# A change to a kernel

A Trainium2 kernel in Tile. Each change is traced through the code before it is run; then its result is given, and at the end why.

## The inputs

From the reference program:

~~~python
D_MODEL = 1024
BATCH = 1
SEQ = 512
DEPTH = 2
ATTN_HEADS = 8
ATTN_KV_HEADS = 2
ATTN_HEAD_DIM = D_MODEL // ATTN_HEADS
ATTN_WIDTH = ATTN_HEADS * ATTN_HEAD_DIM
ATTN_KV_WIDTH = ATTN_KV_HEADS * ATTN_HEAD_DIM
ATTN_ROT_DIM = ATTN_HEAD_DIM // 4
IDX_HEADS = 8
IDX_DIM = 64
IDX_ROT_DIM = IDX_DIM // 4
INDEX_TOPK = 256
Q_BLOCK = 128
ROPE_THETA = 500000.0
GDN_HEADS = 8
GDN_DK = 128
GDN_DV = 128
GDN_QK_WIDTH = GDN_HEADS * GDN_DK
GDN_WIDTH = GDN_HEADS * GDN_DV
GDN_QKV_WIDTH = 2 * GDN_QK_WIDTH + GDN_WIDTH
CONV_K = 4
CHUNK = 64
N_BRANCH = 2
NORM_EPS = 1e-6
IN_SPLITS = [
    ATTN_WIDTH,
    ATTN_KV_WIDTH,
    ATTN_KV_WIDTH,
    ATTN_WIDTH,
    IDX_HEADS * IDX_DIM,
    IDX_DIM,
    IDX_HEADS,
    GDN_QKV_WIDTH,
    GDN_WIDTH,
    GDN_HEADS,
    GDN_HEADS,
    N_BRANCH * D_MODEL,
]
IN_COLS = sum(IN_SPLITS)
IN_SPLIT_IDX = [sum(IN_SPLITS[:i + 1]) for i in range(len(IN_SPLITS) - 1)]
N_MIXERS = 2
N_LAYERS_A = (DEPTH + 1) // 2
PLE_DIM = 256
def setup_inputs(seed=0):
    out = dict(first_inputs(seed))
    for name, value in second_inputs(seed + 1).items():
        if name != "x":
            out[name + "_2"] = value
    return out
def setup_inputs(seed=0):
    import zlib
    import numpy as np
    out = dict(_drawn_inputs(seed))
    spreads = {}
    factors = {'b_rgate_b_2': 43.559,
     'b_igate_b_2': 27.326,
     'b_router_group_2': 3.048,
     'b_router_expert_2': 3.177,
     'norm_ple_2': 4.115,
     'b_ple_gate_2': 31.044,
     'idx_k_gain': 2.67}
    for name, (base, spread) in spreads.items():
        noise = np.random.default_rng([zlib.crc32(name.encode()), seed]).standard_normal(out[name].shape)
        drawn = base * np.exp(spread * noise) if base else spread * noise
        out[name] = __import__('jax').numpy.asarray(drawn.astype(out[name].dtype))
    for name, factor in factors.items():
        out[name] = (out[name] * factor).astype(out[name].dtype)
    return out
~~~

## The kernel

This version passes the check below. Parts that the changes do not touch are left out, as marked.

~~~python
import math
from collections import deque
from contextlib import ExitStack
import numpy as np
import concourse.bass as bass
import concourse.tile as tile
from concourse import mybir
F32 = mybir.dt.float32
FR = mybir.dt.float32r
BF = mybir.dt.bfloat16
I32 = mybir.dt.int32
U32 = mybir.dt.uint32
U8 = mybir.dt.uint8
AF = mybir.ActivationFunctionType
OP = mybir.AluOpType
AX = mybir.AxisListType
P = 128
D = 1024
S = 512
KT = D // P
NC = S // P
IN_COLS = 9304
C_Q, C_K, C_V, C_ZA, C_QI, C_KI, C_WI = 0, 1024, 1280, 1536, 2560, 3072, 3136
C_QKV, C_ZB, C_BETA, C_A, C_GATE = 3144, 6216, 7240, 7248, 7256
HEADS, DH = 8, 128
EPS = 1e-6
THETA = 500000.0
TOPK = 128
NEG_FILL = -3.0e38
MARK = -3.4e38
N_EXP, D_EXP = 32, 512
BLK = 64
BASE = 16
LRU_ORDER = [(x[0], int(x[1:])) for x in ("u0 u1 u2 u3 g0 u4 g1 g2 u5 y0 g4 u6 g3 y1 g5 u7 y2 y3 g6 g8 y4 g7 g9 y5 g10 g12 y6 g13 g11 y7 g14 g15").split()]
AHEAD = 6
MAX_OVF = 16
N_SLOT = 2 * S
KEEP = {"tmp", "y0", "y1", "X", "bc", "nm", "nr", "nwi", "nwg", "nwq"}
SHARED = {"w", "wh", "wl"}
def dram_ap(t, offset, ap):
    return bass.AP(tensor=t.tensor, offset=t.offset + offset, ap=ap)
class Parts:
    def __init__(self, net, tags):
        self.net, self.tags, self.room = net, tags, {}
    def __call__(self, j):
        g = j // 4
        if g not in self.room:
            self.room[g] = [self.net.t([P, 4, S], tag, bufs, FR) for tag, bufs in self.tags[2 * g:2 * g + 2]]
        return [x[:, j % 4] for x in self.room[g]]
    def get(self):
        return [[self(j)[i] for j in range(KT)] for i in range(2)]
class Norm:
    def __init__(self, net, gain, tags=(("X", 4),) * 4):
        self.net, self.gain, self.parts, self.tot = net, gain, Parts(net, tags), []
    def add(self, j, x):
        net, g = self.net, self.gain[:, j:j + 1]
        h, l = self.parts(j)
        net.nc.scalar.activation(h, x, AF.Copy, scale=g)
        net.nc.vector.scalar_tensor_tensor(l, x, g, h.bitcast(F32), op0=OP.mult, op1=OP.subtract)
        net.squares(j, x, self.tot)
    def done(self):
        net = self.net
        r = net.rstd(net.sums(self.tot))
        net.x_in = self.parts.get(), r, net.spread(r)
class RowNorm(Norm):
    def add(self, j, x):
        super().add(j, x)
        if j == 0:
            self.whole = [self.net.t([P, 4, S], "pk", 2) for _ in range(2)]
        self.net.nc.scalar.activation(self.whole[j // 4][:, j % 4], x, AF.Copy, scale=self.gain[:, j:j + 1])
    def done(self):
        net = self.net
        net.x_in = self.parts.get(), net.rstd(net.sums(self.tot)), self.whole
class TwoNorms(Norm):
    def __init__(self, net, gain, gain2):
        g = net.c([P, KT], "gain12")
        net.nc.vector.tensor_mul(g, gain, gain2)
        super().__init__(net, g)
        self.first, self.tot2, self.xs = gain, [], []
    def add(self, j, x):
        super().add(j, x)
        self.net.squares(j, x, self.tot2, self.first)
        self.xs.append(x)
# ... lines 84 to 97 left out
    def __init__(self, net, gain):
        self.net, self.gain, self.tot, self.o = net, gain, [], []
    def add(self, j, x):
        net, g = self.net, self.gain[:, j:j + 1]
        xg = net.tmp()
        net.nc.scalar.activation(xg, x, AF.Copy, scale=g)
        tp = net.transpose4(lambda c: xg[:, c * P:(c + 1) * P])
        if j % 4 == 0:
            self.o.append(net.t([P, NC, S], "X", 4))
        net.nc.vector.tensor_copy(self.o[-1][:, :, (j % 4) * P:(j % 4 + 1) * P], tp.rearrange("p (c d) -> p c d", c=NC))
        net.squares(j, x, self.tot)
    def done(self):
        net = self.net
        r = net.rstd(net.sums(self.tot))
        out = net.out.rearrange("b (c p) d -> p (b c) d", p=P)
        for g, o in enumerate(self.o):
            for c in range(NC):
                if c % 2:
                    net.nc.scalar.activation(o[:, c], o[:, c], AF.Copy, scale=r[:, c:c + 1])
                else:
                    net.nc.vector.tensor_scalar(o[:, c], o[:, c], r[:, c:c + 1], None, op0=OP.mult)
                if c % 2:
                    net.nc.sync.dma_start(out[:, c - 1:c + 1, g * S:(g + 1) * S], o[:, c - 1:c + 1])
class Plain:
    def __init__(self, net):
        self.net, self.xs = net, []
    def add(self, j, x):
        self.xs.append(x)
    def done(self):
        net = self.net
        o = net.out.rearrange("b (c p) d -> p (b c) d", p=P)
        for g in range(2):
            t = net.t([P, NC, S], "w", net.nw)
            for j in range(4):
                tp = net.transpose4(lambda c: self.xs[4 * g + j][:, c * P:(c + 1) * P])
                net.nc.scalar.activation(t[:, :, j * P:(j + 1) * P], tp.rearrange("p (c d) -> p c d", c=NC), AF.Copy)
            net.nc.sync.dma_start(o[:, :, g * S:(g + 1) * S], t)
class Net:
    def __init__(self, ctx, tc, a, out):
        self.ctx, self.tc, self.nc, self.a, self.out = ctx, tc, tc.nc, a, out
        pool = lambda name, **kw: ctx.enter_context(tc.tile_pool(name=name, bufs=1, **kw))
        self.const = pool("const")
        self.keep = pool("keep")
        self.sb = self.top = None
        self.ps = pool("ps", space=bass.MemoryType.PSUM)
        self.dram = pool("dram", space=bass.MemoryType.DRAM)
        self.n = 0
        self.ahead = {}
        self.queue, self.ready, self.raw = [], [], {}
    def t(self, shape, tag, bufs=2, dt=F32):
        self.n += 1
        pool = self.keep if tag in KEEP else self.sb if tag in SHARED or self.top is None else self.top
        return pool.tile(list(shape), dt, name=f"{tag}_{self.n}", tag=tag, bufs=bufs)
    def c(self, shape, name, dt=F32):
        return self.const.tile(list(shape), dt, name=name, tag=name, bufs=1)
    def f(self, shape, name, dt=F32):
        return self.t(shape, name, 1, dt)
    def tmp(self, dt=F32):
        return self.t([P, S], "tmp", 8, dt)
    def acc(self):
        self.n += 1
        return self.ps.tile([P, S], F32, name=f"acc_{self.n}", tag="acc", bufs=3)
    def aux(self):
        self.n += 1
        return self.ps.tile([P, S], F32, name=f"aux_{self.n}", tag="aux", bufs=5)
    def parts(self, tag, bufs):
        return Parts(self, [(tag, bufs)] * 4)
# ... lines 165 to 177 left out
    def columns(self, name, rows):
        nc = self.nc
        r = self.tmp()[:, :P]
        n = 0
        for ap, cnt in rows:
            nc.sync.dma_start(r[n:n + cnt], ap)
            n += cnt
        ps = self.aux()
        nc.tensor.transpose(ps[:, :n], r[:n], self.ident[:n, :n])
        c = self.c([P, n], name)
        nc.vector.tensor_copy(c, ps[:, :n])
        return c
# ... lines 190 to 206 left out
    def param_rows(x):
        names = " ".join(f"a{i}" for i in range(len(x.shape)))
        f = x.rearrange(f"{names} -> ({names})")
        return f.rearrange("(r p) -> r p", p=P), int(f.shape[0]) // P
# ... lines 211 to 267 left out
        self.before = self.c([P, P], "before", BF)
        v.tensor_scalar(self.before, jp, 0.0, None, op0=OP.is_gt)
# ... lines 270 to 273 left out
    def rope_tables(self):
# ... lines 275 to 298 left out
        TWO_PI = 2.0 * math.pi
# ... lines 300 to 302 left out
        MAGIC = 12582912.0
        def wrapped(dst, src):
            k = self.tmp()[:src.shape[0]]
            v.tensor_scalar(k, src, 1.0 / TWO_PI, MAGIC, op0=OP.mult, op1=OP.add)
            v.tensor_scalar(k, k, -MAGIC, None, op0=OP.add)
            v.scalar_tensor_tensor(dst, k, -c1, src, op0=OP.mult, op1=OP.add)
            v.scalar_tensor_tensor(dst, k, -c2, dst, op0=OP.mult, op1=OP.add)
            v.scalar_tensor_tensor(dst, k, -c3, dst, op0=OP.mult, op1=OP.add)
            v.tensor_scalar(dst, dst, math.pi - 1e-6, -(math.pi - 1e-6), op0=OP.min, op1=OP.max)
        def late():
            p2, p3 = self.tmp(I32)[:32], self.tmp()[:32]
            nc.sync.dma_start(p2, dram_ap(a["positions"], 0, [[0, 32], [1, S]]))
            v.tensor_copy(p3, p2)
            return table(32, 0, "ra", p3)
# ... lines 317 to 348 left out
    def split(self, h, l, x):
        self.nc.scalar.activation(h, x, AF.Copy)
        self.nc.vector.tensor_sub(l, x, h.bitcast(F32))
    def transpose4(self, src):
        ps = self.aux()
        for c in range(NC):
            self.nc.tensor.transpose(ps[:, c * P:(c + 1) * P], src(c), self.ident)
        return ps
    def rstd(self, m, scale=None):
        v = self.nc.vector
        e = self.t([P, NC], "nm", 4)
        if scale is None:
            v.tensor_scalar(e, m, 1.0 / D, EPS, op0=OP.mult, op1=OP.add)
        else:
            v.scalar_tensor_tensor(e, m, 1.0 / D, scale, op0=OP.mult, op1=OP.mult)
            v.tensor_scalar(e, e, EPS, None, op0=OP.add)
        r = self.t([P, NC], "nr", 6)
        self.rsqrt(r, e, NC)
        return r
    def spread(self, r):
        ps = self.aux()
        for c in range(NC):
            self.nc.tensor.matmul(ps[:, c * P:(c + 1) * P], r[:, c:c + 1].to_broadcast([P, P]), self.ident,
                                  start=True, stop=True)
        bc = self.t([P, S], "bc", 3)
        self.nc.scalar.activation(bc, ps, AF.Copy)
        return bc
    def sums(self, tiles):
        ps = self.aux()
        for c in range(NC):
            for i, t in enumerate(tiles):
                self.nc.tensor.matmul(ps[:, c:c + 1], t[:, c * P:(c + 1) * P], self.ones, start=(i == 0),
                                      stop=(i == len(tiles) - 1))
        return ps[:, 0:NC]
# ... lines 383 to 395 left out
    def wraw(self, src, row, col, n=256, kt=KT):
        w = self.t([P, 2048], "w", self.nw)
        w = w[:, :kt * n].rearrange("p (k n) -> p k n", k=kt)
        self.nc.sync.dma_start(w, dram_ap(src, col, [[row, P], [row * P, kt], [1, n]]))
        return w
    def wsplit(self, w):
        kt, n = w.shape[1], w.shape[2]
        bufs = 4 if self.wide else 3
        r = lambda x: x[:, :kt * n].rearrange("p (k n) -> p k n", k=kt)
        h = r(self.t([P, 1024], "wh", bufs, FR))
        l = r(self.t([P, 1024], "wl", bufs, FR))
        self.split(h, l, w)
        return h, l
    def wparts(self, w):
        for j in range(0, w.shape[2], P):
            yield self.wsplit(w[:, :, j:j + P])
    def small_weights(self, l):
        w_in = self.a["w_in"][l]
        w = self.t([P, 2048], "w", self.nw).rearrange("p (k n) -> p k n", k=KT)
        for half in range(2):
            self.nc.sync.dma_start(w[:, :, P + 64 * half:P + 64 * half + 64],
                                   dram_ap(w_in, C_KI, [[IN_COLS, P], [IN_COLS * P, KT], [1, 64]]))
        for dst, col in ((0, C_BETA), (8, C_A), (16, C_WI)):
            self.nc.sync.dma_start(w[:, :, dst:dst + 8], dram_ap(w_in, col, [[IN_COLS, P], [IN_COLS * P, KT], [1, 8]]))
        return self.wsplit(w[:, :, P:2 * P]), w[:, :, 0:24]
    def mm3(self, ps, wh, wl, xh, xl):
        kt = len(xh)
        mm = self.nc.tensor.matmul
        for k in range(kt):
            mm(ps, wh[:, k], xh[k], start=(k == 0), stop=False)
            mm(ps, wh[:, k], xl[k], start=False, stop=False)
            mm(ps, wl[:, k], xh[k], start=False, stop=(k == kt - 1))
    def plan(self, *products):
        for src, row, col, n, *kt in products:
            first = col % 256 if n == P else 0
            for j in range(first, first + n, P):
                self.queue.append((src, row, col - first + j // 256 * 256, j % 256, kt[0] if kt else KT))
    def fetch(self, depth):
        while self.queue and len(self.ready) < depth:
            src, row, col, k, kt = self.queue.pop(0)
            pair = src.tensor.name, src.offset, col
            if kt == 4:
                w = self.t([P, S], "bc", 3).rearrange("p (k n) -> p k n", k=kt)
                self.nc.sync.dma_start(w, dram_ap(src, col + k, [[row, P], [row * P, kt], [1, P]]))
                self.ready.append((pair[:2] + (col + k,), self.wsplit(w)))
                continue
            if pair in self.raw:
                w = self.raw.pop(pair)
            else:
                w = self.raw[pair] = self.wraw(src, row, col, 256, kt)
            self.ready.append((pair[:2] + (col + k,), self.wsplit(w[:, :, k:k + P])))
    def take(self, src, col):
        self.fetch(1)
        key, parts = self.ready.pop(0)
        assert key == (src.tensor.name, src.offset, col)
        return parts
    def dense(self, src, row, col, n, x):
        for j in range(0, n, P):
            wh, wl = self.take(src, col + j)
            ps = self.acc()
            self.mm3(ps, wh, wl, *x)
            self.fetch(2)
            yield j // P, ps
    def rope(self, x, dst, n, tabs, perm):
        v = self.nc.vector
        cs, sn = tabs
        sh = self.tmp()
        v.stream_shuffle(sh[:n], x[:n], perm)
        v.tensor_mul(sh[:n], sh[:n], sn[:n])
        tmp = self.tmp()
        v.tensor_mul(tmp[:n], x[:n], cs[:n])
        v.tensor_add(dst[:n], tmp[:n], sh[:n])
    def first_layer(self, l, xs, nxt, then):
# ... lines 469 to 472 left out
        pair = lambda p: [(w_in, IN_COLS, C_QKV + c + 256 * p, 256) for c in (1024, 0, 2048)]
# ... lines 474 to 478 left out
        xd = self.dram.tile([KT, P, S], F32, name=f"xd{l}", tag=f"xd{l}", bufs=1)
        wk, ws = self.ahead.pop(l, None) or self.small_weights(l)
# ... lines 481 to 500 left out
        ps = self.acc()[:24]
        self.mm3(ps, *self.wsplit(ws), *X)
        sm = self.tmp()
        act.activation(sm[:24], ps, AF.Copy)
# ... lines 505 to 529 left out
        G = self.t([P, HEADS, NC], "G", 1)
# ... lines 531 to 535 left out
        gd = self.dram.tile([32, P], F32, name=f"gd{l}", tag=f"gd{l}", bufs=1)
# ... lines 537 to 545 left out
        for b in range(1, NC):
            W = P * (b + 1)
# ... lines 548 to 561 left out
        def selection():
            for b in range(1, NC):
                arr = sel[b]
                for _ in range(TOPK // 8):
                    m8 = self.t([P, 8], "m8", 4)
                    v.max(m8, arr)
                    v.match_replace(arr, m8, arr, MARK)
                    yield
                v.tensor_scalar(arr, arr, MARK, -1.0, op0=OP.is_equal, op1=OP.add)
        filler = selection()
        yd = self.dram.tile([HEADS, P, S], F32, name=f"yd{l}", tag=f"yd{l}", bufs=1)
        n = HEADS // 2
        steps = [{} for _ in range(n)]
        zd = self.dram.tile([HEADS, P, S], F32, name=f"zd{l}", tag=f"zd{l}", bufs=1)
        def gates(h0):
            for j, z in self.gated(w_in, C_ZA, C_GATE, [h0]):
                if z is not None:
                    nc.sync.dma_start(zd[j], z)
                yield
# ... lines 581 to 599 left out
        def behind():
            for p in range(n + 1):
                if p < n:
                    yield from self.gdn_dense(steps[p], l, p, w_in, beta, eG, gd)
                    yield "dense"
                if p > 1:
                    yield from self.gdn_out(steps[p - 2], l, w_in, yd)
                for h0 in early[p]:
                    yield from gates(h0)
                if p == n:
                    yield from keys()
                yield "done"
        side = behind()
        while next(side) != "done":
            pass
        for p in range(n):
            inverse = self.gdn_inverse(steps[p], G)
            ready = False
            def more(k):
                nonlocal ready
                for _ in range(k):
                    if not ready:
                        ready = next(side) == "done"
                    if p > 1:
                        next(filler, None)
            for k in (0, 0, 0, 0, 4, 1, 1, 1, 1, 1):
                next(inverse)
                more(k)
            for _ in inverse:
                more(1)
            for _ in self.gdn_scan(steps[p]):
                more(1)
            while not ready:
                more(1)
        for _ in filler:
# ... lines 635 to 652 left out
        if l == 0:
            self.moe_constants()
        filler = self.gated(w_in, C_ZA, C_GATE, [h0 for h0 in range(0, HEADS, 2) if h0 not in first])
        zs = {}
        def fill():
            j, z = next(filler, (0, None))
            if z is not None:
                zs[j] = z
        scale = DH ** -0.5
        mh, ml = [], []
        def scores(h0, b):
            g = h0 // 4
            W = P * (b + 1)
# ... lines 666 to 701 left out
        def values(h0, b, pts):
# ... lines 703 to 705 left out
            for k0, nk, (ph, pl) in pts:
                for k in range(nk):
                    vs, ps = slice((k0 + k) * P, (k0 + k + 1) * P), slice(k * 256, (k + 1) * 256)
                    for i, (x, y) in enumerate(((vh, ph), (vh, pl), (vl, ph))):
                        pe.matmul(op[:, 0:256], x[:, vs], y[:, ps], start=(k0 + k + i == 0),
                                  stop=(k0 + k == b and i == 2))
            act.activation(ys[g][:, h0 % 4:h0 % 4 + 2, b * P:(b + 1) * P],
                           op[:, 0:256].rearrange("p (h q) -> p h q", h=2), AF.Copy)
# ... lines 714 to 746 left out
    def mixed(self, j):
        tag, bufs = (("dm", 2), ("dt", 4), ("dt", 4), ("ty", 8), ("ty", 8), ("ty", 8), ("ty", 8), ("cp", 2))[j]
        return [self.t([P, S + 3 if tag == "cp" else S], tag, bufs, FR)[:, 0:S] for _ in range(2)]
    def gated(self, w_in, cz, cg, tiles=range(0, 8, 2)):
        nc = self.nc
# ... lines 752 to 762 left out
            for j, ps in self.dense(w_in, IN_COLS, cg + j0 * P, 256, X):
                t = self.tmp()
                nc.vector.tensor_mul(t, ps, bc)
                nc.scalar.activation(t, t, AF.Tanh, scale=0.5)
                nc.vector.scalar_tensor_tensor(zs[j], t, 1.0, zs[j], op0=OP.add, op1=OP.mult)
                yield j0 + j, zs[j]
    def softplus(self, out, x, n):
        v, act = self.nc.vector, self.nc.scalar
        sh = [P, n]
        f = lambda y: y.rearrange("p h c -> p (h c)") if len(y.shape) == 3 else y
        o, x = f(out), f(x)
        u = self.t(sh, f"spu{n}", 1)
        act.activation(u, x, AF.Abs)
        act.activation(u, u, AF.Exp, scale=-1.0)
        d = self.t(sh, f"spd{n}", 1)
        v.tensor_scalar(d, u, 2.0, None, op0=OP.add)
        v.reciprocal(d, d)
        v.tensor_mul(u, u, d)
        z = u
        v.tensor_mul(d, z, z)
        q = self.t(sh, f"spq{n}", 1)
        v.tensor_scalar(q, d, 2.0 / 17, 2.0 / 15, op0=OP.mult, op1=OP.add)
        for k in (13, 11, 9, 7, 5, 3, 1):
            v.tensor_mul(q, q, d)
            v.tensor_scalar(q, q, 2.0 / k, None, op0=OP.add)
        v.tensor_mul(q, q, z)
        v.scalar_tensor_tensor(o, x, 0.0, q, op0=OP.max, op1=OP.add)
    def conv(self, ps, taps, left, right, bias=None, out=None):
        nc = self.nc
        n = len(taps)
        cp = self.t([P, D], "yb", 2) if self.wide else self.t([P, S + 3], "cp", 2)
        if left:
            nc.gpsimd.memset(cp[:, 0:left], 0.0)
        if right:
            nc.gpsimd.memset(cp[:, left + S:left + S + right], 0.0)
        if isinstance(ps, tuple):
            nc.vector.tensor_mul(cp[:, left:left + S], *ps)
        else:
            nc.scalar.activation(cp[:, left:left + S], ps, AF.Copy)
        cv = self.tmp() if out is None else out
        if bias is None:
            nc.scalar.activation(cv, cp[:, 0:S], AF.Copy, scale=taps[0])
        else:
            nc.scalar.activation(cv, cp[:, 0:S], AF.Identity, scale=taps[0], bias=bias)
        for i in range(1, n):
            nc.vector.scalar_tensor_tensor(cv, cp[:, i:i + S], taps[i], cv, op0=OP.mult, op1=OP.add)
        return cv
    def gdn_dense(self, s, l, p, w_in, beta, eG, gd):
        nc = self.nc
        v, act, pe = nc.vector, nc.scalar, nc.tensor
        X, _, bc = self.x_in
        if p % 2:
            y0, y1 = (self.t([P, 4, S], f"y{i}", 1) for i in range(2))
            qk = [y0[:, 2 * i:2 * i + 2].rearrange("p a (b c t) -> p (a b) c t", b=2, c=2) for i in range(2)]
            kn, vn = [y1[:, i] for i in range(2)], [y1[:, 2 + i] for i in range(2)]
        else:
            qk = [self.t([P, NC, 2, P], f"qk{i}", 1) for i in range(2)]
            kn, vn = [[self.t([P, S], n, 2) for _ in range(2)] for n in ("kn", "vn")]
        sv = self.t([P, 2, 2, NC], "ssqv", 2)
        r4 = lambda x: x.rearrange("p (c t) -> p c t", c=NC)
        for which, name in ((0, "k"), (1, "q"), (2, "v")):
            base = C_QKV + {"q": 0, "k": 1024, "v": 2048}[name] + 256 * p
            tile0 = {"q": 0, "k": 8, "v": 16}[name] + 2 * p
            for j, ps in self.dense(w_in, IN_COLS, base, 256, X):
                taps = [self.w_conv[l][:, 24 * i + tile0 + j:24 * i + tile0 + j + 1] for i in range(4)]
                cv = self.conv((ps, bc), taps, 3, 0)
                th = self.tmp()
                act.activation(th, cv, AF.Tanh, scale=0.5)
                if name == "v":
                    dst = self.tmp()
                    v.scalar_tensor_tensor(dst, th, 1.0, cv, op0=OP.add, op1=OP.mult)
                    tp = self.transpose4(lambda c: dst[:, c * P:(c + 1) * P])
                    act.activation(vn[j], tp, AF.Copy)
                else:
                    v.scalar_tensor_tensor(qk[j][:, :, which, :], r4(th), 1.0, r4(cv), op0=OP.add, op1=OP.mult)
                    if name == "k":
                        tp = self.transpose4(lambda c: qk[j][:, c, which, :])
                        act.activation(kn[j], tp, AF.Copy)
                        for c in range(NC):
                            jk = self.t([P, P], "jk", 1)
                            act.activation(jk, kn[j][:, c * P:(c + 1) * P], AF.Square, accum_out=sv[:, 0, j, c:c + 1])
                        v.tensor_scalar(sv[:, 0, j], sv[:, 0, j], 4 * EPS, None, op0=OP.add)
                    else:
                        sq = self.tmp()
                        act.activation(r4(sq), qk[j][:, :, which, :], AF.Square)
                        v.tensor_scalar(sv[:, 1, j], self.sums([sq]), 4 * EPS, None, op0=OP.add)
                yield
        rn = self.t([P, 2, 2, NC], "rn", 2)
        self.rsqrt(rn.rearrange("p a b c -> p (a b c)"), sv.rearrange("p a b c -> p (a b c)"), 16)
        hs = slice(2 * p, 2 * p + 2)
        cA = self.t([P, 2, NC], "cA", 2)
        v.tensor_mul(cA, rn[:, 0], rn[:, 0])
        v.scalar_tensor_tensor(cA, cA, -1.0, beta[:, hs], op0=OP.mult, op1=OP.mult)
        cS = self.t([P, 2, NC], "cS", 2)
        v.tensor_mul(cS, cA, eG[:, hs])
        vs = self.t([P, 2, NC], "vs", 2)
        v.scalar_tensor_tensor(vs, rn[:, 0], 0.5, beta[:, hs], op0=OP.mult, op1=OP.mult)
        rq = self.t([P, 2, NC], "rq", 2)
        v.tensor_scalar(rq, rn[:, 1], DH ** -0.5, None, op0=OP.mult)
        eq = self.t([P, 2, NC], "eq", 2)
        v.tensor_mul(eq, rq, eG[:, hs])
        gb = [self.t([P, S], "gb", 2) for _ in range(2)]
        for i in range(2):
            nc.sync.dma_start(gb[i], dram_ap(gd, (2 * p + i) * S, [[0, P], [1, S]]))
        s.update(gb=gb, p=p, qk=qk, KD=[r4(x) for x in kn], VB=[r4(x) for x in vn], cA=cA, cS=cS, vs=vs, rq=rq, eq=eq)
    def gdn_inverse(self, s, G):
        nc = self.nc
        v, act, pe, pool = nc.vector, nc.scalar, nc.tensor, nc.gpsimd
        r4 = lambda x: x.rearrange("p (c t) -> p c t", c=NC)
        b4 = lambda x: x.unsqueeze(1).to_broadcast([P, NC, P])
        s["U"], s["PT"], s["EL"] = U, PT, EL = [], [], []
        NA, Y = [], []
# ... lines 875 to 931 left out
        T = []
# ... lines 933 to 960 left out
        H = P // 2
# ... lines 962 to 1018 left out
    def gdn_out(self, s, l, w_in, yd):
# ... lines 1020 to 1022 left out
        for _, z in self.gated(w_in, C_ZB, C_GATE + D, [2 * p]):
            if z is not None:
                zb.append(z)
            yield
        for i in range(2):
            o = s["oN"][i]
            nc.gpsimd.tensor_mul(o, o, s["orr"][:, i].unsqueeze(2).to_broadcast([P, NC, P]))
            tp = self.transpose4(lambda c: o[:, c])
            nc.vector.scalar_tensor_tensor(zb[i], tp, self.gdn_g[:, l:l + 1], zb[i], op0=OP.mult, op1=OP.mult)
            nc.sync.dma_start(yd[2 * p + i], zb[i])
    def short_conv(self, xs, nxt, then):
# ... lines 1034 to 1036 left out
        w = a["w_in_a_2"][0]
        self.plan(*[(w, 3 * D, c * D + 256 * q, 256) for q in range(4) for c in range(3)], (a["w_out_a_2"][0], D, 0, D))
        bc2 = self.t([P, S], "bc", 3)
        v.tensor_mul(bc2, bc, bc)
        ms = self.parts("w", self.nw)
        for j0 in range(0, KT, 2):
# ... lines 1043 to 1048 left out
            for j, ps in self.dense(w, 3 * D, 2 * D + j0 * P, 256, X):
                taps = [self.w_conv_a[:, 8 * i + j0 + j:8 * i + j0 + j + 1] for i in range(3)]
                cv = self.conv((ct[j], ps), taps, 1, 1)
                v.tensor_mul(cv, bt[j], cv)
                self.split(*ms(j0 + j), cv)
        self.out_proj(xs, ms.get(), a["w_out_a_2"][0], nxt, then)
    def out_proj(self, xs, ms, w, nxt, then):
        for j, ps in self.dense(w, D, 0, D, ms):
            if j == 5:
                then()
            self.nc.vector.tensor_add(xs[j], xs[j], ps)
            nxt.add(j, xs[j])
    def lru_gate(self, n):
        half, d, gate, ct = n // 8, n // 4 % 2, n // 2 % 2, n % 2
        src = self.a["w_rgate_b_2" if gate == 0 else "w_igate_b_2"][0, d]
        return half, d, gate, ct, dram_ap(src, half * 512 * 256, [[1, 1]])
    def plan_lru(self):
        w = self.a["w_in_b_2"][0]
        for kind, n in LRU_ORDER:
            if kind == "g":
                *_, ct, src = self.lru_gate(n)
                self.plan((src, 256, ct * P, P, 4))
            else:
                self.plan((w, 2 * D, (D if kind == "u" else 0) + n * P, P))
        self.plan((self.a["w_out_b_2"][0], D, 0, D))
    def rg_lru(self, xs):
        nc, a = self.nc, self.a
# ... lines 1076 to 1087 left out
        def u_branch(j):
            ps = next(self.dense(w, 2 * D, D + j * P, P, X))[1]
            taps = [self.w_conv_b[:, 8 * i + j:8 * i + j + 1] for i in range(4)]
            self.split(*us(j), self.conv((ps, bc), taps, 2, 1, self.conv_bias[:, j:j + 1]))
        def y_branch(j):
            ps = next(self.dense(w, 2 * D, j * P, P, X))[1]
            y, q = self.tmp(), self.tmp()
            v.tensor_mul(y, ps, bc)
            act.activation(q, y, AF.Square, scale=math.sqrt(0.044715))
            v.scalar_tensor_tensor(q, q, 1.0, y, op0=OP.add, op1=OP.mult)
            act.activation(q, q, AF.Tanh, scale=math.sqrt(2.0 / math.pi))
            gs.append(self.t([P, S], f"lg{j}", 1))
            v.scalar_tensor_tensor(gs[j], q, 1.0, y, op0=OP.add, op1=OP.mult)
        gs, highs = [], {}
        rooms = {}
        def low(j):
            key, shape, tag, bufs = (j // 2, [P, 2, S], "yb", 2) if j < 4 else (4, [P, 4, S], "X", 4)
            if key not in rooms:
                rooms[key] = self.t(shape, tag, bufs, FR)
            return rooms[key][:, j % shape[1]]
        gate_rooms = {}
        for kind, n in LRU_ORDER:
# ... lines 1110 to 1120 left out
            for nb in range(2):
# ... lines 1122 to 1138 left out
                u = self.tmp()
                nc.gpsimd.tensor_add(u, *[x.bitcast(F32) for x in us(j)])
                v.scalar_tensor_tensor(t2[:, q], tr[q], 1.0, t2[:, q], op0=OP.add, op1=OP.mult)
                v.scalar_tensor_tensor(ti, ti, 1.0, u, op0=OP.add, op1=OP.mult)
# ... lines 1143 to 1152 left out
    def route_weights(self, i):
        w = self.t([P, 1024], "wh", 4, FR)[:, 0:KT * 72].rearrange("p (k n) -> p k n", k=KT)
        self.split(w[:, :, 0:36], w[:, :, 36:72], self.wrt[i])
        self.ahead["route"] = w
        self.fold36 = self.t([P, 36], "fold36", 1)
        self.nc.vector.tensor_add(self.fold36, self.ident[:, 0:36], self.ident[:, 36:72])
    def route(self, i):
# ... lines 1160 to 1176 left out
        def r(*shape, dt=F32):
            n[0] += 1
            return self.t([P] + list(shape), f"rt{n[0]}", 1, dt)
# ... lines 1180 to 1185 left out
        def top1(l, k):
            mx, key, km, oh = r(NC), r(NC, k), r(NC), r(NC, k)
            v.tensor_reduce(mx, l, axis=AX.X, op=OP.max)
            v.tensor_tensor(key, l, b3(mx, k), op=OP.is_equal)
            v.tensor_tensor(key, key, row(self.prio[:, 8 - k:], k), op=OP.mult)
            v.tensor_reduce(km, key, axis=AX.X, op=OP.max)
            v.tensor_tensor(oh, key, b3(km, k), op=OP.is_equal)
            return mx, oh
# ... lines 1194 to 1219 left out
        E = r(2, NC, 32)
# ... lines 1221 to 1232 left out
        for k in range(2):
            R = self.tmp(FR).rearrange("p (c b s) -> p c b s", c=NC, b=2)
            v.tensor_tensor(R, rnk[:, k * NC:(k + 1) * NC].unsqueeze(2).unsqueeze(3).to_broadcast([P, NC, 2, BLK]),
                            self.slot1.unsqueeze(1).unsqueeze(1).to_broadcast([P, NC, 2, BLK]), op=OP.is_equal)
            for c in range(NC):
                pe.matmul(mps, R[:, c].rearrange("p b s -> p (b s)"), idk[:, k, c], start=(k + c == 0),
                          stop=(k == 1 and c == NC - 1))
        tk = self.t([P, N_EXP // 2], "tk", 1, I32)
        tk2 = self.t([P, N_EXP], "tk2", 1, I32)
        self.tokens(tk2, mps)
        for b in range(2):
            v.tensor_copy(tk[b * BLK:(b + 1) * BLK], tk2[b * BLK:(b + 1) * BLK, b::2])
        mp = self.t([BLK, N_EXP], "mp", 1, I32)
        self.slots(mp, mps[:BLK])
        def weights():
            def softsum(l, mx, k):
                e, s_ = r(NC, k), r(NC)
                v.tensor_tensor(e, l, b3(mx, k), op=OP.subtract)
                act.activation(e, e, AF.Exp)
                v.tensor_reduce(s_, e, axis=AX.X, op=OP.add)
                v.reciprocal(s_, s_)
                return s_
            pg = softsum(lg, mg, 4)
            p1 = softsum(ls, m1, 8)
            p2, den = r(NC), r(NC)
            v.tensor_sub(p2, m2, m1)
            act.activation(p2, p2, AF.Exp)
            v.tensor_mul(p2, p2, p1)
            v.tensor_add(den, p1, p2)
            v.reciprocal(den, den)
            v.tensor_mul(den, den, pg)
            wt = r(2, NC)
            v.tensor_mul(wt[:, 0], p1, den)
            v.tensor_mul(wt[:, 1], p2, den)
            return wt
        def further():
            cnt, nov, nst, df = r(32), r(32), r(32), r(32)
            v.tensor_copy(cnt, rk[:, 128:160])
            v.tensor_scalar(nov, cnt, float(BLK), None, op0=OP.is_gt)
            for k in range(2, S // BLK):
                v.scalar_tensor_tensor(nov, cnt, float(k * BLK), nov, op0=OP.is_gt, op1=OP.add)
            v.tensor_tensor_scan(nst, self.one32, nov, 0.0, OP.mult, OP.add)
            v.tensor_sub(df, nst, nov)
            v.tensor_scalar(df, df, float(BLK), None, op0=OP.mult)
            place, past = r(2 * NC), r(2 * NC)
            v.tensor_tensor(f1(t2), f1(E), over_c(df), op=OP.mult)
            v.tensor_reduce(place, f1(t2), axis=AX.X, op=OP.add)
            v.scalar_tensor_tensor(place, rnk, float(-BLK), place, op0=OP.add, op1=OP.add)
            v.tensor_scalar(past, rnk, float(BLK), None, op0=OP.is_gt)
            v.tensor_mul(place, place, past)
            t5, bx = self.tmp().rearrange("p (b e) -> p b e", b=MAX_OVF), r(MAX_OVF)
            v.tensor_tensor(t5, self.io32[:, 0:MAX_OVF].unsqueeze(2).to_broadcast([P, MAX_OVF, 32]),
                            nst.unsqueeze(1).to_broadcast([P, MAX_OVF, 32]), op=OP.is_ge)
            v.tensor_reduce(bx, t5, axis=AX.X, op=OP.add)
            more = r(1 + MAX_OVF, dt=I32)
            v.tensor_copy(more[:, 0:1], nst[:, 31:32])
            v.tensor_scalar(more[:, 1:], bx, float(N_EXP - 1), None, op0=OP.min)
            return place, more
        return table, tk, mp, further, weights
    def tokens(self, tk, ps):
        v = self.nc.vector
        v.tensor_scalar(tk, ps, -1.0, 0.0, op0=OP.add, op1=OP.max)
        v.tensor_scalar(tk, tk, 1, None, op0=OP.logical_shift_right)
    def slots(self, mp, ps):
        v = self.nc.vector
        em = self.t([BLK, N_EXP], "em", 1)[:, :ps.shape[1]]
        v.tensor_scalar(em, ps, 0.0, float(1 << 20), op0=OP.is_equal, op1=OP.mult)
        v.scalar_tensor_tensor(mp, ps, -1.0, em, op0=OP.add, op1=OP.add)
    def rows(self, i, gx, rstd):
        nc = self.nc
        table = self.dram.tile([S, D], F32, name=f"xr{i}", tag=f"xr{i}", bufs=1)
        for c in range(NC):
            o = self.t([P, D], "xg", 2)
            for half in range(2):
                tp = self.transposed(lambda j: gx[half][:, j], c)
                ov = o.rearrange("t (q h p) -> t h p q", q=8, h=2)[:, half]
                tv = tp.rearrange("t (p q) -> t p q", q=8)
                nc.scalar.activation(ov, tv, AF.Copy, scale=rstd[:, c:c + 1])
            nc.gpsimd.dma_start(table[c * P:(c + 1) * P], o)
        return table
    def transposed(self, x, c):
        tp = self.aux()
        for j in range(4):
            self.nc.tensor.transpose(tp[:, j * P:(j + 1) * P], x(j)[:, c * P:(c + 1) * P], self.ident)
        return tp
    def gather(self, table, idx, m):
        nc = self.nc
        v, act, pe = nc.vector, nc.scalar, nc.tensor
        xg = self.t([P, D], "xg", 2)
        nc.gpsimd.indirect_dma_start(out=xg[:m], out_offset=None, in_=table[:, :],
                                     in_offset=bass.IndirectOffsetOnAxis(ap=idx, axis=0),
                                     bounds_check=S - 1, oob_is_err=False)
# ... lines 1325 to 1339 left out
    def apart(self, ins, first):
        if not first:
            self.group = []
        for o in self.group:
            self.tc.declare_no_dep(ins.ins, o.ins, reason="different rows")
        self.group.append(ins)
    def weights(self, i, e, k, part=None):
        src = self.a[("w_exp_gate_2", "w_exp_up_2", "w_exp_down_2")[k // 2]][i]
        n, first = (4, 0) if part is None else (2, 2 * part)
        w = self.t([P, n * S], *(("w", self.nw) if part is None else ("wo", 1)))
        first += k % 2 * 4
        if k < 4:
            at, ap = first * S, [[D * D_EXP // P, P], [1, n * S]]
        else:
            at, ap = first // 2 * P * D, [[D, P], [P * D, n // 2], [1, D]]
        self.load = self.nc.sync.dma_start(w if k < 4 else w.rearrange("p (f n) -> p f n", n=D), bass.AP(
            tensor=src.tensor, offset=src.offset + e * (D * D_EXP) + at, ap=ap))
        return w.rearrange("p (q n) -> p q n", n=S)
    def cut(self, w, room=1):
        m = w.shape[1]
        if room:
            h, l = [self.t([P, 1024], tag, 4, FR).rearrange("p (q n) -> p q n", n=S) for tag in ("wh", "wl")]
        else:
            x = self.t([P, 4, S], "X", 4, FR)
            h, l = x[:, 0:2], x[:, 2:4]
        self.split(h[:, :m], l[:, :m], w)
        return h, l
    def inner(self, ps, x, k, h, l, also):
        pe = self.nc.tensor
        pk, xf = x
        for q in range(h.shape[1]):
            pe.matmul(ps, pk[:, k + q], h[:, q], start=(k + q == 0), stop=False)
            if also is not None:
                pe.matmul(ps[0:BLK], xf, also, start=False, stop=False, skip_group_check=True)
            pe.matmul(ps, pk[:, k + q], l[:, q], start=False, stop=also is not None)
    def middle(self, gu):
        nc = self.nc
# ... lines 1377 to 1388 left out
        self.split(hk[:, :, 0:BLK], hk[:, :, BLK:P], hv)
        return hk, hv
    def outer(self, pss, hid, k, h, l, also):
        pe = self.nc.tensor
        hk, hv = hid
        for c in range(2):
            pe.matmul(pss[c], hk[:, k], h[:, c], start=(k == 0), stop=False)
        if also is not None:
            for c in range(2):
                pe.matmul(pss[c][0:BLK], hv[:, 3], also[:, c], start=False, stop=False, skip_group_check=True)
        for c in range(2):
            pe.matmul(pss[c], hk[:, k], l[:, c], start=False, stop=also is not None)
    def finish(self, pss, room, mp, ym):
        nc = self.nc
        y = self.t([P, D], "yb", 2)[:BLK]
        for half, ps in enumerate(pss):
            yl = room()[:BLK]
            nc.scalar.activation(yl, ps[BLK:P], AF.Copy)
            nc.vector.tensor_add(y[:, half * S:(half + 1) * S], ps[0:BLK], yl)
        return nc.gpsimd.indirect_dma_start(out=ym[:, :], out_offset=bass.IndirectOffsetOnAxis(ap=mp, axis=0),
                                            in_=y, in_offset=None, bounds_check=N_SLOT - 1, oob_is_err=False)
    def pin(self):
        block = self.tc.nc.cur_bb
        if block is not self.pinned[0]:
            self.pinned = [block, None, {}]
        traced = block.bb.instructions
        _, last, at = self.pinned
        start = 0 if last is None else next(k for k in reversed(range(len(traced))) if traced[k] is last) + 1
        for x in traced[start:]:
            if x.engine in self.compute:
                if x.engine in at and last is not None:
                    self.tc.add_manual_dep(x, at[x.engine], mybir.DependencyInfo(
                        mybir.DependencyClass.NoSync, mybir.DependencyReason.DATA), reason="pinned")
                at[x.engine] = x.name
        self.pinned[1] = traced[-1]
    def moe(self, i, xs, nxt):
        nc, a = self.nc, self.a
        v, act, pe = nc.vector, nc.scalar, nc.tensor
        self.compute = [nc.tensor.engine, nc.vector.engine, nc.scalar.engine]
        ym = self.dram.tile([N_SLOT, D], F32, name=f"ym{i}", tag=f"ym{i}", bufs=1)
        table, tk, mp, further, weights = self.route(i)
        pair = lambda q: self.gather(table, tk[:, q:q + 1], P)
        g = pair(0)
        next(g)
        place, more = further()
        ws = {}
        for k in range(2):
            ws[0, k] = self.weights(i, 0, k)
        cb = self.t([P, 1], "cb", 1)
        v.memset(cb, 0.0)
        with self.tc.issue_after(self.load.ins):
            extra = nc.values_load(more[0:1, 0:1], min_val=0, max_val=MAX_OVF)
        with self.tc.For_i(0, extra, 1) as b:
            eo = nc.sync.value_load(more[0:1, bass.ds(b + 1, 1)], min_val=0, max_val=N_EXP - 1)
            sl = self.t([P, BLK], "sl", 1)
            v.tensor_scalar(sl, self.slot1, cb, None, op0=OP.add)
            v.tensor_scalar(cb, cb, float(BLK), None, op0=OP.add)
            bc = lambda x: x.unsqueeze(1).to_broadcast([P, NC, BLK])
            mps = self.aux()[:BLK, 0:1]
            for k in range(2):
                sk = self.t([P, S], "bc", 3).rearrange("p (c s) -> p c s", c=2 * NC)[:, 0:NC]
                v.tensor_tensor(sk, place[:, k * NC:(k + 1) * NC].unsqueeze(2).to_broadcast([P, NC, BLK]), bc(sl),
                                op=OP.is_equal)
                for c in range(NC):
                    pe.matmul(mps, sk[:, c], self.ids[:, k * NC + c:k * NC + c + 1], start=(k + c == 0),
                              stop=(k == 1 and c == NC - 1))
            mc, tc = self.t([BLK, 1], "mc", 1, I32), self.t([BLK, 1], "tc", 1, I32)
            self.slots(mc, mps)
            self.tokens(tc, mps)
            go = self.gather(table, tc, BLK)
            next(go)
            self.overflow(i, eo, next(go)[0], mc, ym)
        self.tc.no_sync_barrier()
        wt = self.experts(i, ws, [next(g)], pair, mp, ym, weights)
        self.plan((a["w_ple_gate_2"][i], D, 0, D))
        self.fetch(1)
        pp = self.ple_products(i)
        for g in range(2):
            mg = [self.t([P, 2, 2, S], "X", 4) for _ in range(2)]
            for c in range(NC):
                yc = mg[c // 2][:, c % 2]
                nc.sync.dma_start(yc, ym.rearrange("(c p k) d -> c p k d", p=P, k=2)[c][:, :, g * S:(g + 1) * S])
                act.activation(yc[:, 0], yc[:, 0], AF.Copy, scale=wt[:, 0, c:c + 1])
                v.scalar_tensor_tensor(yc[:, 0], yc[:, 1], wt[:, 1, c:c + 1], yc[:, 0], op0=OP.mult, op1=OP.add)
            for j in range(4):
                tp = self.transpose4(lambda c: mg[c // 2][:, c % 2, 0, j * P:(j + 1) * P])
                v.tensor_add(xs[4 * g + j], xs[4 * g + j], tp)
                nxt.add(4 * g + j, xs[4 * g + j])
        return pp
    def overflow(self, i, e, x, mp, ym):
        room = lambda: self.t([P, S], "bc", 3)
        gu = []
        for up in range(2):
            ps = self.acc()
            for k in range(0, KT, 2):
                w = self.weights(i, e, 2 * up + k // 4, k // 2 % 2)
                m = 1 if k == KT - 2 else 2
                h, l = self.cut(w[:, 0:m])
                self.inner(ps, x, k, h[:, :m], l[:, :m], w[:, 1] if m == 1 else None)
            gu.append(room())
            self.nc.scalar.activation(gu[up], ps, AF.Copy)
        hid = self.middle(gu)
        pss = [self.acc() for _ in range(2)]
        for k in (0, 1):
            self.outer(pss, hid, k, *self.cut(self.weights(i, e, 4, k)), None)
        w = self.weights(i, e, 5, 1)
        for c in range(2):
            self.nc.tensor.matmul(pss[c][0:BLK], hid[1][:, 3], w[:, c], start=False, stop=False, skip_group_check=True)
        h, l = self.cut(self.weights(i, e, 5, 0))
        for c in range(2):
            for part in (h, l):
                self.nc.tensor.matmul(pss[c], hid[0][:, 2], part[:, c], start=False, stop=part is l)
        self.finish(pss, room, mp, ym)
    def experts(self, i, ws, xs2, pair, mp, ym, weights):
        nc = self.nc
        act = nc.scalar
        units = []
        for e in range(N_EXP + 1):
            if e < N_EXP:
                units += [(e, k, part) for k in range(4) for part in range(2)]
            if e:
                units += [(e - 1, 4, 0), (e - 1, 4, 1), (e - 1, 5, 0)]
        ready = deque()
        acc, gu, hid, g = {}, {}, {}, None
        self.pinned = [None, None, {}]
        for n in range(len(units) + AHEAD):
            if n < len(units):
                e, k, part = units[n]
                if part == 0 and (e, k) not in ws:
                    ws[e, k] = self.weights(i, e, k)
                w = ws[e, k]
                m = 1 if k in (1, 3) and part else 2
                also = w[:, 3] if m == 1 else w[:, 2:4] if k == 5 else None
                h, l = self.cut(w[:, 2 * part:2 * part + m], n // 4 % 2)
                ready.append((h[:, :m], l[:, :m], also))
            self.pin()
            if n < AHEAD:
                continue
            e, k, part = units[n - AHEAD]
            if k < 4:
                if (k, part) == (0, 0) and e % 2 == 0 and e + 2 < N_EXP:
                    g = pair(e // 2 + 1)
                    next(g)
                if (k % 2, part) == (0, 0):
                    acc[e] = self.acc()
                self.inner(acc[e], xs2[e // 2][e % 2], 4 * (k % 2) + 2 * part, *ready.popleft())
                if (k % 2, part) == (1, 1):
                    gu.setdefault(e, []).append(self.tmp())
                    act.activation(gu[e][-1], acc[e], AF.Copy)
                if (k, part) == (0, 1) and e:
                    hid[e - 1] = self.middle(gu.pop(e - 1))
                if (k, part) == (2, 1) and e % 2 and e + 1 < N_EXP:
                    xs2.append(next(g))
                if (e, k, part) == (2, 2, 0):
                    wt = weights()
            else:
                r = k % 2 * 2 + part
                if e == N_EXP - 1 and r == 0:
                    hid[e] = self.middle(gu.pop(e))
                if r == 0:
                    acc[e, "y"] = [self.acc() for _ in range(2)]
                self.outer(acc[e, "y"], hid[e], r, *ready.popleft())
                if r == 2:
                    self.apart(self.finish(acc.pop((e, "y")), self.tmp, mp[:, e:e + 1], ym), e)
            self.pin()
        return wt
    def ple_products(self, i):
        nc, a = self.nc, self.a
        pr = self.t([P, D], "xg", 2).rearrange("p (c d) -> p c d", c=NC)
        nc.sync.dma_start(pr, a["p_2"][i, 0].rearrange("(c p) d -> p c d", p=P))
        w = self.wraw(a["w_ple_2"][i], D, 0, D, 2)
        hl = self.t([P, 4, S], "pk", 2, FR)
        for k in range(2):
            tp = self.transpose4(lambda c: pr[:, c, k * P:(k + 1) * P])
            self.split(hl[:, k], hl[:, 2 + k], tp)
        pp = []
        for j0 in range(0, KT, 4):
            p4 = self.t([P, 4, S], "w", self.nw)
            wh, wl = self.wsplit(w[:, :, j0 * P:(j0 + 4) * P])
            for j in range(4):
                ps = self.acc()
                cs = slice(j * P, (j + 1) * P)
                self.mm3(ps, wh[:, :, cs], wl[:, :, cs], (hl[:, 0], hl[:, 1]), (hl[:, 2], hl[:, 3]))
                nc.scalar.activation(p4[:, j], ps, AF.Copy, scale=0.5)
                pp.append(p4[:, j])
        return pp
    def ple(self, i, xs, pp, nxt, then):
        nc, a = self.nc, self.a
        v, act = nc.vector, nc.scalar
        X, _, bc = self.x_in
        for j, ps in self.dense(a["w_ple_gate_2"][i], D, 0, D, X):
            if j == 5:
                then()
# ... lines 1582 to 1584 left out
            act.activation(t, t, AF.Tanh, scale=0.5, bias=self.hb_ple[:, col:col + 1])
            v.scalar_tensor_tensor(t, t, 1.0, pp[j], op0=OP.add, op1=OP.mult)
            v.tensor_add(xs[j], xs[j], t)
            nxt.add(j, xs[j])
    def phase(self, name, nw, wide):
        self.sub = ExitStack()
        self.nw, self.wide = nw, wide
        self.sb = self.sub.enter_context(self.tc.tile_pool(name=name, bufs=1, reuse_waits="tile"))
        return self.sub
    def part(self, name):
        s = ExitStack()
        self.top = s.enter_context(self.tc.tile_pool(name=name, bufs=1, reuse_waits="tile"))
        return s
    def moe_constants(self):
        nc, a = self.nc, self.a
        v, pool = nc.vector, nc.gpsimd
        self.rb, self.wrt = [], []
        for i in range(2):
# ... lines 1603 to 1621 left out
    def load_x(self, nxt):
        nc = self.nc
        xs = self.xtiles()
        xr = self.a["x"].rearrange("b (c p) (g d) -> g p (b c) d", p=P, g=4)
        x2 = [self.t([P, 4 * S], "w", self.nw).rearrange("p (g c d) -> p g c d", g=2, c=NC) for _ in range(2)]
        for g in range(4):
            nc.sync.dma_start(x2[g // 2][:, g % 2], xr[g])
        for j in range(KT):
            ps = self.transpose4(lambda c: x2[j // 4][:, j // 2 % 2, c, (j % 2) * P:(j % 2 + 1) * P])
            nxt.add(j, ps)
            nc.vector.tensor_copy(xs[j], ps)
        return xs
    def xtiles(self):
        self.xt = y = [self.t([P, 4, S], f"y{g}", 1) for g in range(2)]
        return [y[j // 4][:, j % 4] for j in range(KT)]
def build(tc, a, out, stop=None):
    with ExitStack() as ctx:
# ... lines 1639 to 1651 left out
                def then():
                    if stop == f"f{l}":
                        pass
                    elif l == 0:
                        n.ahead[1] = n.small_weights(1)
# ... lines 1657 to 1660 left out
        with n.phase("second", 6, True):
            for i in range(2):
                plain = lambda s, gain, **kw: Plain(n) if stop == f"{s}{i}" else Norm(n, gain, **kw)
                part = "moe"
                if i:
                    with n.part("lru"):
                        ms = n.rg_lru(xs)
                with n.part(f"moe{i}"):
                    nxt = Plain(n) if stop == f"m{i}" else RowNorm(n, n.g_ffn[i])
                    then = lambda: n.route_weights(i)
# ... lines 1671 to 1677 left out
                    nxt = plain("e", n.g_ple[i], tags=(("pk", 2), ("pk", 2), ("w", 6), ("w", 6)))
                    pp = n.moe(i, xs, nxt)
                    nxt.done()
                    if stop == f"e{i}":
                        return
                    nxt = Plain(n) if stop == f"p{i}" else LastNorm(n, n.g_final2) if i else Norm(n, n.g_mix[1])
                    n.ple(i, xs, pp, nxt, n.plan_lru if i == 0 and stop != "p0" else lambda: None)
                    nxt.done()
                    if stop == f"p{i}":
                        return
_INS = ['x', 'positions', 'norm_gain', 'w_in', 'conv_w', 'a_log', 'dt_bias', 'gdn_norm_gain', 'idx_k_gain', 'w_out',
        'final_gain', 'p_2', 'norm_mix_2', 'w_in_a_2', 'conv_a_2', 'w_out_a_2', 'w_in_b_2', 'conv_b_2',
        'conv_bias_b_2', 'w_rgate_b_2', 'b_rgate_b_2', 'w_igate_b_2', 'b_igate_b_2', 'lam_b_2', 'w_out_b_2',
        'norm_ffn_2', 'w_router_group_2', 'b_router_group_2', 'w_router_expert_2', 'b_router_expert_2',
        'w_exp_gate_2', 'w_exp_up_2', 'w_exp_down_2', 'norm_ple_2', 'w_ple_2', 'w_ple_gate_2', 'b_ple_gate_2',
        'norm_final_2']
_OUTS = [((1, 512, 1024), 'float32')]
def kernel(**inputs):
# ... lines 1696 to 1699 left out
    for name in _INS:
        x = np.ascontiguousarray(inputs[name])
        arrays[f"in_{name}_dram"] = x
        aps[name] = nc.dram_tensor(f"in_{name}_dram", x.shape, mybir.dt.from_np(x.dtype), kind="ExternalInput").ap()
    outs = [nc.dram_tensor(f"out_{i}_dram", shape, mybir.dt.from_np(np.dtype(dtype)), kind="ExternalOutput").ap()
# ... lines 1705 to 1710 left out
~~~

## The check

Each version is built for the chip and then run in the instruction-level simulator with its race detector on. The run must end, and the outputs must be finite and agree with the reference within bounds. A version can fail by a data race, a semaphore race, a deadlock, NaN or inf, wrong values, a read of memory that it has not written, or a refusal by the build. The simulator fills memory that was never written with NaN and refuses most reads of bytes that still belong to an earlier tile. Tile gives a tile its slot at its first write; tiles of one tag take their slots in the order in which the code first writes them, while other ready work may be reordered; a deadlock over slots is found when the kernel is built.

## Change 1, to the kernel above

~~~diff
--- before.py
+++ after.py
@@ -1431,11 +1431,12 @@
         g = pair(0)
         next(g)
         place, more = further()
-        ws = {}
-        for k in range(2):
-            ws[0, k] = self.weights(i, 0, k)
         cb = self.t([P, 1], "cb", 1)
         v.memset(cb, 0.0)
+        wt = self.experts(i, {}, [next(g)], pair, mp, ym, weights)
+        self.plan((a["w_ple_gate_2"][i], D, 0, D))
+        self.fetch(1)
+        pp = self.ple_products(i)
         with self.tc.issue_after(self.load.ins):
             extra = nc.values_load(more[0:1, 0:1], min_val=0, max_val=MAX_OVF)
         with self.tc.For_i(0, extra, 1) as b:
@@ -1459,10 +1460,6 @@
             next(go)
             self.overflow(i, eo, next(go)[0], mc, ym)
         self.tc.no_sync_barrier()
-        wt = self.experts(i, ws, [next(g)], pair, mp, ym, weights)
-        self.plan((a["w_ple_gate_2"][i], D, 0, D))
-        self.fetch(1)
-        pp = self.ple_products(i)
         for g in range(2):
             mg = [self.t([P, 2, 2, S], "X", 4) for _ in range(2)]
             for c in range(NC):
~~~

### Trace

1. Hunks.
 - Hunk 1 drops `ws = {}` and the two preloads `self.weights(i, 0, k)` (tag "w", two of 6). It puts `experts(i, {}, [next(g)], ...)`, `plan`, `fetch(1)` and `ple_products` before `values_load` and the `For_i`. Tags touched include "w", "wh", "wl", "X", "pk", "xg", "tmp", "acc", "aux", and DRAM `ym`.
 - Hunk 2 removes the same four lines after `no_sync_barrier()`.

2. Names. `self.load` was set by the removed preloads; who sets it now? `experts` finds `(e, k) not in ws` at n=0 and calls `self.weights`, which assigns `self.load`. The last assignment is for e=31, k=5. It is traced in the same block before `with self.tc.issue_after(self.load.ins)`, so the edge points backwards. `g` is still the generator at `next(g)`; `for g in range(2)` comes later. `wt` and `pp` are bound before the merge loop. The local `tc` made in the loop does not shadow `self.tc`.

3. Rows of `ym`. Expert blocks scatter ranks within the first 64 of each expert; `slots` sends empty places to about 1<<20, beyond `N_SLOT - 1`, and `oob_is_err=False` skips them. The loop adds 64 to `cb` before the next trip and matches `place`, which `past` makes nonzero only for rank > 64. Does either order overwrite the other's row? No: the two rank sets are disjoint, and the merge reads `ym` after both. With extra=0 every rank is at most 64 and the experts fill all 1024 rows.

4. Ordering on `ym`. `apart` declares independence only within `self.group`, reset at e=0; the loop's `finish` result never enters it. The loop scatter therefore keeps its tracked write-after-write dependency on the expert scatters, and the `sync.dma_start(yc, ym...)` reads keep theirs. Can a zero-trip loop lose the wait on the 32 scatters? Tile generates all semaphores, and values set before a dynamic loop must be covered outside its body. The original likewise carried a gather and two weight loads over this loop. No printed line removes an edge here.

5. Tiles live across the loop. `more`, `place` and the tiles of `weights()` come from `r`, whose tag `rt{n}` is unique with one buffer, so nothing takes their bytes. `cb` has its own tag and its memset precedes the loop. `table`, `self.slot1` and `self.ids` are not rewritten. The two `p4` tiles (2 × 8 KiB) and `raw` hold three of six "w" slots. Does the body need "w"? `overflow` always passes `part` as 0 or 1, so it takes tag "wo". No "w" demand.

6. "wh"/"wl". `fetch(1)` leaves one pair in `self.ready` over the loop. The body makes 8 cuts for gate/up and 3 for down. Each pair is consumed by its matmuls before the next cut is needed, so one live pair suffices and three slots remain of four. Strict rotation would stick on the held slot, but slots come from a free pool. This closes as feasible.

7. Other tags in the body. "bc" (3): the `sk` tiles are read before the `gu` rooms are written; `ple_products` uses no "bc". "xg" (2): formerly `pair(0)` was held across the loop; now it is consumed earlier, and `pr` is released after its transposes. "pk" (2): `hl` is finished by `mm3`. Part of `gather` and `middle` is left out; their callers' lifetimes get no longer. PSUM: `ple_products` evacuates each `acc` into `p4`; the body peaks at two.

8. `pin`. The block is now the one holding `route` and `further`. At the first call `last` is None, so the scan records only `at` and adds no edge. Later calls find `last` in the same list; each edge runs from a later traced instruction to an earlier one. Could the chain starve the unpinned earlier work? Tiles of one tag are first written in code order, so a pinned cut cannot take a slot before an earlier tile of that tag. In code order the "X", "wh" and "w" demands fit: `route` has finished with its X parts and wh tile, and six units ahead equal the old pipeline without preloads. No cycle forms.

9. Removed preloads. They only issued early; units (0,0) and (0,1) load inside `experts` with the same address expression. Pool space depends on tags and bufs, none of which changed. The arithmetic per row is unchanged, so the values are too.

10. Weighing. The riskiest new access is the merge read of `ym` across a loop that may run zero times, closed by tracked dependencies with only pairs of different experts' scatters exempted. Next is the "wh" pair held across the body, closed by the three free slots. No fault is met, so the forecast is a pass. The remaining doubt lies in loop bookkeeping and omitted lines.

Verdict before the run: it passes the check (chance of passing: 77 in 100).

### Result

The version deadlocked.

~~~text
DeadlockException: Deadlock detected!
Tile wh_4423_19151 (needed by I-19083, BassTileLoopBlock from kernel.py::1442) is waiting for a slot of tag 'wh' of pool 'second' (bufs=4); only 1 of that tag's slots is held (by wh_4388_18972), but this control-flow block can't start until as many are free as its body uses.
If the tiles on a line above must be live at the same time, raise bufs= for their tag or give some of them another tag.
  line 1703, in kernel: with tile.TileContext(nc) as tc:
~~~

## Trying a fix

The message says that the loop block `I-19083` of line 1442 wants tag `wh` of pool `second`, where one of four slots is held by `wh_4388_18972`, and that the block cannot start until as many are free as its body uses. `overflow` makes eight cuts for gate and up and three for down, each with `room=1`, so the body uses all four `wh` and all four `wl` slots. Change 1 put `self.fetch(1)` before the `For_i`; its `wsplit` pair stays in `self.ready` until `ple`, which follows the loop. Three free slots never become four. With the loop's body and the buffer counts as they are, the repair must leave both tags empty at the loop's entry. Issuing the fetch after the barrier does so; `plan` only queues, and the two pairs of `ple_products` are used up by `mm3` before the loop.

~~~diff
--- before.py
+++ after.py
@@ -1436,5 +1436,4 @@
         wt = self.experts(i, {}, [next(g)], pair, mp, ym, weights)
         self.plan((a["w_ple_gate_2"][i], D, 0, D))
-        self.fetch(1)
         pp = self.ple_products(i)
         with self.tc.issue_after(self.load.ins):
@@ -1461,4 +1460,5 @@
             self.overflow(i, eo, next(go)[0], mc, ym)
         self.tc.no_sync_barrier()
+        self.fetch(1)
         for g in range(2):
             mg = [self.t([P, 2, 2, S], "X", 4) for _ in range(2)]
~~~

No `wh` or `wl` tile outlives the loop's entry, so the block can take four of each. The two `p4` tiles still hold "w" slots there, but the body takes "wo" instead. After the loop, "w" holds two `p4` tiles, one raw tile and two of the norm: five of six. The experts and the products stay ahead of the loop. What remains is another tag held into the block through left-out lines, or lost ordering on `ym` over a loop of no trips. Chance of passing: 82 in 100.

The patched version passed the check.

The pass shows that `experts` and `ple_products` can stay ahead of the loop once only `self.fetch(1)` moves behind `self.tc.no_sync_barrier()`; the patched version was not run on a chip. For the check, the patch cures the fault. It gives up one part of the change: the issue of the `w_ple_gate_2` load and split before the loop. Its two hunks are one move. Both tags, `wh` and `wl`, are freed by it.

## Why change 1 failed

For `wh`, whose held tile the body does not use, the message gives the deciding rule: a control-flow block "can't start until as many are free as its body uses". A slot whose last reader cannot run before the block, as here behind `self.tc.no_sync_barrier()`, is then never released, because those readers wait for the block and the block waits for the slot. Before the change, the fetch stood after `self.tc.no_sync_barrier()`, so no `wh` or `wl` pair waited over the loop.

On a chip. The build stops while the instructions are being ordered, so no program exists and nothing reaches a chip.

The trace in hindsight. Step 6 went wrong. It found the held pair and counted the 11 cuts correctly, then closed with "one live pair suffices and three slots remain of four" and "slots come from a free pool". It assumed without checking that a dynamic loop draws its slots one by one as straight-line code does, whereas the loop is scheduled as one block that needs its body's `wh` and `wl` slots free at the start.

The printed code offered the comparison: `cut` asks for tag `wh` with 4 buffers inside `For_i`, and `fetch` appends to `self.ready` a tile of the same tag and pool that nothing in the loop pops.

Step 8's "No cycle forms" can stand only for the pinned chain that it examined; it tested tag order and not the block's entry. Step 10 repeats the error by calling the pair closed. The check in step 5, that the body takes no "w" slot, was the right form of question: the patched version passed with the two `p4` tiles still held over the loop.

To carry over. When a change moves work ahead of a dynamic loop or another control-flow block, list every tile that stays live across the block and, for each tag whose held tiles the body does not itself use (as here `wh` and `wl`, unlike `cb`), compare the free slots with the number of slots the body uses as a whole (at most the tag's `bufs`), not with the number live at any moment inside it.
